# A change to a kernel

A Trainium2 kernel in Tile. Each change is traced through the code before it is run; then its result is given, and at the end why.

## The inputs

From the reference program:

~~~python
D_MODEL = 1024
BATCH = 1
SEQ = 128
DEPTH = 1
DEC_BATCH = 1
DEC_SEQ = 512
PAST_LEN = 256
GRID_W = 64
D_MIX = D_MODEL
D_RWKV = D_MIX // 2
HEAD_A = 64
N_HEADS_A = D_RWKV // HEAD_A
D_FNET = D_MIX // 4
N_FNET_GROUPS = 4
FNET_GW = D_FNET // N_FNET_GROUPS
D_POOL = D_MIX - D_RWKV - D_FNET
POOL_WINDOWS = (2, 4, 8, 16)
POOL_GW = D_POOL // len(POOL_WINDOWS)
DECAY_LORA = 64
AAA_LORA = 64
GATE_LORA = 128
N_DIR = 2
D_FF = 4 * D_MODEL
RMS_EPS = 1e-6
GN_EPS = 64e-5
R_OFF = 0
K_OFF = R_OFF + D_RWKV
V_OFF = K_OFF + D_RWKV
WD_OFF = V_OFF + D_RWKV
AD_OFF = WD_OFF + N_DIR * DECAY_LORA
GD_OFF = AD_OFF + N_DIR * AAA_LORA
SHIFT_END = GD_OFF + GATE_LORA
F_OFF = SHIFT_END
P_OFF = F_OFF + D_FNET
D_IN = P_OFF + D_POOL
kernel_name = "hybrid_rwkv7_fnet_pool_prefix_dit_step"
F32 = jnp.float32
_drawn_inputs = setup_inputs
def setup_inputs(seed: int = 0) -> dict:
    key = jax.random.key(seed)
    ks = jax.random.split(key, 32)
    nrm = lambda k, shape, s: jax.random.normal(k, shape, F32) * s
    D = D_MODEL
    return {
        "x_prompt": nrm(ks[0], (BATCH, SEQ, D), 1.0),
        "x_sample": nrm(ks[1], (DEC_BATCH, DEC_SEQ, D), 1.0),
        "state_wkv": nrm(ks[2], (DEC_BATCH, DEPTH, N_DIR, N_HEADS_A, HEAD_A, HEAD_A), 0.5),
        "c": nrm(ks[3], (DEC_BATCH, D), 1.0),
        "c_ctx": nrm(ks[4], (D,), 1.0),
        "w_ada": nrm(ks[5], (DEPTH, D, 6 * D), 0.5 * D ** -0.5),
        "b_ada": nrm(ks[6], (DEPTH, 6 * D), 0.02),
        "norm1_g": 1.0 + nrm(ks[7], (DEPTH, D), 0.05),
        "w_in": nrm(ks[8], (DEPTH, D, D_IN), D ** -0.5),
        "mu_shift": jax.random.uniform(ks[9], (DEPTH, SHIFT_END), F32),
        "w0": jax.random.uniform(ks[10], (DEPTH, N_DIR, D_RWKV), F32, -6.0, -1.0),
        "w_up": nrm(ks[11], (DEPTH, N_DIR, DECAY_LORA, D_RWKV), 0.1 * DECAY_LORA ** -0.5),
        "a0": nrm(ks[12], (DEPTH, N_DIR, D_RWKV), 0.1),
        "a_up": nrm(ks[13], (DEPTH, N_DIR, AAA_LORA, D_RWKV), 0.1 * AAA_LORA ** -0.5),
        "g_up": nrm(ks[14], (DEPTH, GATE_LORA, D_RWKV), GATE_LORA ** -0.5),
        "k_k": 0.85 + nrm(ks[15], (DEPTH, D_RWKV), 0.05),
        "k_a": 1.0 + nrm(ks[16], (DEPTH, D_RWKV), 0.05),
        "r_k": nrm(ks[17], (DEPTH, N_HEADS_A, HEAD_A), 0.1),
        "ln_x_w": 1.0 + nrm(ks[18], (DEPTH, D_RWKV), 0.05),
        "ln_x_b": nrm(ks[19], (DEPTH, D_RWKV), 0.02),
        "w_fnet": nrm(ks[20], (DEPTH, N_FNET_GROUPS, FNET_GW, FNET_GW), FNET_GW ** -0.5),
        "w_pool": nrm(ks[21], (DEPTH, len(POOL_WINDOWS), POOL_GW, POOL_GW), POOL_GW ** -0.5),
        "pool_scale": 1.0 + nrm(ks[22], (DEPTH, D_POOL), 0.05),
        "w_out": nrm(ks[23], (DEPTH, D_MIX, D), D_MIX ** -0.5),
        "norm2_g": 1.0 + nrm(ks[24], (DEPTH, D), 0.05),
        "w_ff1": nrm(ks[25], (DEPTH, D, D_FF), D ** -0.5),
        "w_ff2": nrm(ks[26], (DEPTH, D_FF, D), D_FF ** -0.5),
        "final_norm_g": 1.0 + nrm(ks[27], (D,), 0.05),
    }
def setup_inputs(seed=0):
    import zlib
    import numpy as np
    out = dict(_drawn_inputs(seed))
    spreads = {}
    factors = {'state_wkv': 6.341,
     'w_up': 6.604,
     'ln_x_w': 8.0,
     'ln_x_b': 48.388,
     'pool_scale': 8.0,
     'norm2_g': 4.065}
    for name, (base, spread) in spreads.items():
        noise = np.random.default_rng([zlib.crc32(name.encode()), seed]).standard_normal(out[name].shape)
        drawn = base * np.exp(spread * noise) if base else spread * noise
        out[name] = __import__('jax').numpy.asarray(drawn.astype(out[name].dtype))
    for name, factor in factors.items():
        out[name] = (out[name] * factor).astype(out[name].dtype)
    return out
~~~

## The kernel

This version passes the check below. Parts that the changes do not touch are left out, as marked.

~~~python
import math
from contextlib import ExitStack
import numpy as np
import concourse.bass as bass
import concourse.bacc as bacc
import concourse.tile as tile
from concourse import mybir
from concourse.bass_utils import run_bass_kernel_spmd
F32 = mybir.dt.float32
F32R = mybir.dt.float32r
BF16 = mybir.dt.bfloat16
AF = mybir.ActivationFunctionType
ALU = mybir.AluOpType
PSUM = bass.MemoryType.PSUM
P = 128
D = 1024
KB = 8
NP_ = 128
NS = 512
NT = NP_ + NS
HB = NT // 2
C = 64
NCH = NT // C
NJ = 4
DFF = 4096
K_OFF, V_OFF, WD_OFF, AD_OFF, GD_OFF, F_OFF, P_OFF = 512, 1024, 1536, 1664, 1792, 1920, 2176
DECAY = math.exp(-0.5)
F16 = mybir.dt.float16
HR = (slice(0, 64), slice(64, 128))
FB = 0.7
# ... lines 31 to 45 stand in the diff
LA = 2
LT = 4
# ... lines 48 to 60 left out
NPV = _n
def constants():
# ... lines 63 to 70 left out
        same = (s // (2 * m)) == (t // (2 * m))
# ... lines 72 to 88 left out
    c["dft_c"] = np.tile(np.concatenate([c6, -s6], 1), (2, 1)).astype(f)
# ... lines 90 to 92 left out
    rc = []
# ... lines 94 to 98 left out
def bc(ap, n):
    a = ap.unsqueeze(1)
    return a.broadcast_to([ap.shape[0], n, ap.shape[1]])
class Clock:
# ... lines 103 to 108 stand in the diff
        self.end = 0.0
    def cost(self, e, name, out, a, k):
        n = math.prod(out.shape[1:])
# ... lines 112 to 124 left out
        if e == "V" and name in ("tensor_scalar", "scalar_tensor_tensor") and a[0].space != PSUM and len(a) < 4:
            return 68.0 + 0.52 * n
        if e == "G" and name != "tensor_tensor":
            return 160.0 + 0.83 * n
        return self.FIXED[e] + self.RATE[e] * n
    def tile(self, x):
        t = x.tensor
        n = t.name
        if n not in self.done:
            self.done[n] = self.used[n] = 0.0, "P"
            m = getattr(t, "tag_meta", None)
            if m is not None:
                q = self.slots.setdefault(t.cap_key, [])
                q.append(n)
                b = t.bufs or m.bufs
                if len(q) > b:
                    self.done[n] = self.used[q[-1 - b]]
        return n
# ... lines 143 to 163 stand in the diff
        self.clock, self.key, self.eng = clock, key, eng
    def __getattr__(self, name):
        fn = getattr(self.eng, name)
        key = dict(S="A").get(self.key, "D") if name == "dma_start" else self.key
# ... lines 168 to 172 left out
    def __init__(self, gen, clock, ready=0.0, **kw):
        self.gen, self.clock, self.ready, self.state = gen, clock, ready, None
        self.__dict__.update(kw)
    def step(self):
        c = self.clock
        c.end = self.ready
        self.state = next(self.gen, "end")
        self.ready = c.end + 50.0
        if isinstance(self.state, (int, float)):
            self.ready += self.state
        elif hasattr(self.state, "tensor"):
            self.ready = c.done[self.state.tensor.name][0] + 50.0
        return self.state != "end"
def build(nc, tc, T):
    es = ExitStack()
    DRAM = bass.MemoryType.DRAM
    clock = Clock()
    V = Timed(clock, "V", nc.vector)
    S = Timed(clock, "S", nc.scalar)
    G = Timed(clock, "G", nc.gpsimd)
    PE = Timed(clock, "P", nc.tensor)
    dma = Timed(clock, "D", nc.sync).dma_start
    mm = PE.matmul
# ... lines 196 to 203 left out
    cp = es.enter_context(tc.tile_pool(name="cp", bufs=1))
    wp = es.enter_context(tc.tile_pool(name="wp", bufs=WB))
    dp = es.enter_context(tc.tile_pool(name="dp", bufs=1, space=DRAM))
    psb = es.enter_context(tc.tile_pool(name="psb", bufs=8, space=PSUM))
    def pm():
# ... lines 209 to 231 stand in the diff
        cols = (slice(0, HB), slice(HB, NT + extra))
# ... lines 233 to 241 stand in the diff
            w = wsplit(src, c0, hf, lo_eng)
            for i in range(4):
                gemm_kb(pss, w, a, 4 * hf + i, n == 0 and i == 0, n == len(halves) - 1 and i == 3, extra)
# ... lines 245 to 254 stand in the diff
    S.activation(sgm[:], cc[:], AF.Tanh, scale=0.5)
    V.tensor_scalar(sgm[:], sgm[:], 0.5, 0.5, op0=ALU.mult, op1=ALU.add)
    sil = cp.tile([P, KB, 32], F32, name="sil")
# ... lines 258 to 266 left out
    def ada_steps(k, pool, bufs, nk):
        for h in range(2):
            ps = pm()
            c0 = k * D + 512 * h
            for k2 in range(KB // nk):
                r = pool.tile([P, nk, 512], F32, tag="raw", name="raw", bufs=bufs)
                dma(r[:], T["w_ada"][nk * k2 * P:nk * (k2 + 1) * P, c0:c0 + 512].rearrange("(a p) n -> p a n", p=P))
# ... lines 274 to 282 stand in the diff
            for i in range(4):
                PE.transpose(ps2[:, i * P:(i + 1) * P], asb[:, i * P:(i + 1) * P], ident[:])
            yield
            ms = mod[:, 8 * k + 4 * h:8 * k + 4 * h + 4, :]
            V.tensor_reduce(ms, ps2[:].rearrange("p (n q c) -> p n c q", n=4, q=4)[:, :, 0:2, :], axis=mybir.AxisListType.X, op=ALU.add)
            V.tensor_tensor(ms, ms, pv("b_ada", 8 * k + 4 * h, 4).unsqueeze(2).broadcast_to([P, 4, 2]), op=ALU.add)
# ... lines 289 to 297 left out
    PCS = (slice(0, 512), slice(512, NT))
    mcs = ExitStack()
# ... lines 300 to 310 stand in the diff
    hw0 = const("hw0", [P, 16])
    XR = [[const(f"xr{d}{i}", [P, 2, C]) for i in range(3)] for d in range(2)]
    i2, ik, i16 = const("i2", [P, C]), const("ik", [P, C]), const("i16", [P, C], F16)
    th, adt, sg = const("th", [P, NT]), const("adt", [P, NT]), const("sg", [P, NT])
    acs = ExitStack()
    ap_ = acs.enter_context(tc.tile_pool(name="ap", bufs=1, side="right"))
    hh = ap_.tile([P, KB, NT], F32R, name="hhi")
    hl = ap_.tile([P, KB, NT], F32R, name="hlo")
    act1 = (hh, hl)
    pads = [ap_.tile([P, NT + 4], F32, name=f"pad{i}") for i in range(NPAD)]
    xin = [T["x_prompt"]] + [T["x_sample"][i * P:(i + 1) * P] for i in range(4)]
    with tc.tile_pool(name="xp", bufs=1) as xp:
# ... lines 323 to 332 left out
        for t in range(5):
# ... lines 334 to 339 left out
            for q in range(2):
                ps = pm()
                for i in range(4):
                    kb = 4 * q + i
                    PE.transpose(ps[:, i * P:(i + 1) * P], xt[t][:, kb * P:(kb + 1) * P], ident[:])
                S.copy(xT[:, 4 * q:4 * q + 4, t * P:(t + 1) * P], ps[:].rearrange("p (a b) -> p a b", a=4))
        for kb in range(KB):
            for i, cs in SEG:
# ... lines 348 to 358 stand in the diff
    V.tensor_scalar(hmu[:], pv("mu_shift", 0, 15), 0.5, None, op0=ALU.mult)
    V.tensor_scalar(omu[:], pv("mu_shift", 0, 15), -1.0, 1.0, op0=ALU.mult, op1=ALU.add)
# ... lines 361 to 375 left out
    fpd = [dp.tile([P, NT], F32, name=f"fpd{i}") for i in range(4)]
    ycd = [dp.tile([P, NT], F32, name=f"ycd{i}") for i in range(8)]
    ukd = [[dp.tile([P, NT], F32, name=f"ukd{j}{i}") for i in range(3)] for j in range(NJ)]
# ... lines 379 to 383 left out
    def shift_a(mi, pp, q):
        G.tensor_tensor(q[:, 0:NP_], pp[:, 0:NP_], pp[:, 2:NP_ + 2], op=ALU.add)
        G.tensor_tensor(q[:, NP_:NT], pp[:, NP_ + 2:NT + 2], pp[:, NP_ + 4:NT + 4], op=ALU.add)
        G.tensor_scalar(q[:], q[:], hmu[:, mi:mi + 1], None, op0=ALU.mult)
    def shift_b(mi, pp, q, out):
        om = omu[:, mi:mi + 1]
        V.scalar_tensor_tensor(out[:, 0:NP_], pp[:, 1:1 + NP_], om, q[:, 0:NP_], op0=ALU.mult, op1=ALU.add)
        V.scalar_tensor_tensor(out[:, NP_:NT], pp[:, NP_ + 3:NT + 3], om, q[:, NP_:NT], op0=ALU.mult, op1=ALU.add)
    def proj(col, mi, out, q):
        pp = pads[npad[0] % len(pads)]
        npad[0] += 1
        evac(gemm(w_in, col, act1, V), pp)
        shift_a(mi, pp, q)
        shift_b(mi, pp, q, out)
    def mm2(lhsT, rhs):
        r = []
        for cs in PCS:
            ps = pm()
            w = cs.stop - cs.start
            mm(ps[:, 0:w], lhsT, rhs[:, cs], start=True, stop=True)
            r.append((cs, ps[:, 0:w]))
# ... lines 405 to 415 stand in the diff
        for fb in range(2):
            ps = pm()
            for g in range(2):
                R = HR[g]
                for s_ in range(2):
                    mm(ps[R, s_ * C:(s_ + 1) * C], dftc[R, s_ * C:(s_ + 1) * C], wfn[R, fb, :], start=True, stop=True)
            yield
# ... lines 423 to 431 stand in the diff
                ps = pm()
                mm(ps[:, 0:256], f[:, t * P:(t + 1) * P], cw[:, fb, :, :].rearrange("p a b -> p (a b)"), start=True, stop=True)
# ... lines 434 to 436 left out
            ps = pm()
            for s_ in range(2):
                mm(ps[:, 0:P], gt[:, 0, s_, :], dftp[:, s_ * P:(s_ + 1) * P], start=s_ == 0, stop=s_ == 1)
# ... lines 440 to 452 stand in the diff
            V.tensor_tensor(y[:, NP_:NP_ + H1], pss[0][:, 0:H1], sn[:], op=ALU.add)
            V.tensor_tensor(y[:, NP_ + H1:NT][:, ::-1], pss[0][:, 1:H1 - 1], sn[:, 1:H1 - 1], op=ALU.subtract)
            yield
            S.dma_start(ycd[4 + fb][:], y[:])
    def pool_mix(fp):
# ... lines 458 to 470 stand in the diff
            x3 = x[:, NP_:NT].rearrange("p (a b) -> p a b", b=C)
            def doubling(shape, n, src, sl, tag):
                def new():
                    return fp.tile(shape, F32, tag=tag, name=tag, bufs=2)
# ... lines 475 to 507 left out
            S.dma_start(ycd[6 + pb][:], x[:])
    mp = mcs.enter_context(tc.tile_pool(name="mp", bufs=1))
# ... lines 510 to 531 stand in the diff
        yield
        A = tmp("sq")
        V.tensor_copy(A.rearrange("p (a b) -> p a b", b=C), st[:, 10:20].unsqueeze(2).broadcast_to([P, 10, C]))
# ... lines 535 to 542 left out
        return r
    def begin(j):
# ... lines 545 to 554 stand in the diff
        sq = tmp("sq")
        S.activation(sq, k[:], AF.Square, scale=pv("k_k", j))
        yield
        nkk = mp.tile([P, NT], F32, tag="nkk", name="nkk", bufs=2)
        rr = yield from rsq_bcast(sq, ALU.max, 1e-24, ALU.mult, 1.0)
        for cs, ps in rr:
            V.scalar_tensor_tensor(nkk[:, cs], k[:, cs], nkk_[:, j:j + 1], ps, op0=ALU.mult, op1=ALU.mult)
        c["nkk"] = nkk
        c["kds"] = mp.tile([P, NT], F32, tag="kds", name="kds", bufs=2)
        c["y"] = mp.tile([P, NT], F32, tag="y", name="y", bufs=2)
        vt = mp.tile([P, 5, 2, C], F32, tag="vt", name="vt", bufs=2)
        for p0, np_ in ((0, 3), (3, 2)):
            ps = pm()
            for a in range(np_):
                for i in range(2):
                    ch = 2 * (p0 + a) + 1 - i
                    mm(ps[HR[i], a * P:(a + 1) * P], v[:, ch * C:(ch + 1) * C], ident[:], start=True, stop=True)
            yield
            S.copy(vt[:, p0:p0 + np_].rearrange("p a h c -> p (a h c)"), ps[:, 0:np_ * P])
# ... lines 574 to 585 stand in the diff
    aux, preps, side, slow, gemms = queues = [[] for _ in range(5)]
    then = []
    def task(gen, ready=None, **kw):
        return Task(gen, clock, clock.end if ready is None else ready, **kw)
    def step(q):
        t = q[0]
        if not t.step():
            q.remove(t)
            if q and q is not gemms:
                q[0].ready = max(q[0].ready, t.ready)
    tail = [None]
# ... lines 597 to 602 stand in the diff
            if loads:
                c0, hf = loads.pop(0)
                return wsplit(w_in, c0, hf, V)
        w = load()
        for j, i, off, mi in blocks:
            pss = [pm(), pm()]
            for hf in range(2):
# ... lines 610 to 624 stand in the diff
                def finish(i=i, u=u):
                    yield
                    S.dma_start(fpd[i][:], u[:])
            else:
                pp = pads[npad[0] % len(pads)]
# ... lines 630 to 640 stand in the diff
                        ready.add(j)
            aux.append(task(finish()))
            yield
    ready = {0}
    def prep(c, d, g, pool, out):
# ... lines 646 to 650 left out
        n2 = n // 2
# ... lines 652 to 654 left out
        def gtmp(tag, bufs=1):
            return mp.tile([P, 4 * C], F32, tag=tag, name=tag, bufs=bufs)[:, 0:w]
# ... lines 657 to 660 left out
        ps = pm()
        mm(ps[:, 0:w], wup[rows, js], th[rows, cs], start=True, stop=True)
        t0 = gtmp("t0")
        S.activation(t0, ps[:, 0:w], AF.Tanh, scale=0.5, bias=hw0[:, 4 * d + j:4 * d + j + 1])
        yield
        ps = pm()
        mm(ps[:, 0:w], aup[rows, js], adt[rows, cs], start=True, stop=True)
        ta = gtmp("t4")
# ... lines 669 to 678 left out
        kd = gtmp("t5")
# ... lines 680 to 692 stand in the diff
        if d == 0:
            V.tensor_tensor(AR[:, 0, 0:n, 1:C], n3[:, :, 1:C], P3[:, :, 0:C - 1], op=ALU.mult)
# ... lines 695 to 702 left out
        if c0 not in c["kdone"]:
            c["kdone"].add(c0)
            G.tensor_scalar(c["kds"][:, cs], kd, 1.0, None, op0=ALU.mult)
        else:
# ... lines 707 to 714 stand in the diff
        c0 = chs[0]
        w = n * C
        cs = slice(c0 * C, c0 * C + w)
        def gtile(shape, tag, dt=F32, bufs=None):
            return pool.tile([P] + list(shape), dt, tag=tag, name=tag, **(dict(bufs=bufs) if bufs else {}))
        def s4(ap):
            return ap.rearrange("p (a t b) -> p a t b", t=2, b=C)
        def v4(ps, wd, m=n):
            return ps[:, 0:m * wd].rearrange("p (a b) -> p a b", b=wd)
        EB = gtile([2, 4, 3 * C], "EB")
        BKc = BK[:].rearrange("p a s b -> p (a s b)")
        for h in range(2):
            ps = pm()
            for l in range(n):
# ... lines 729 to 762 stand in the diff
            for h in range(2):
                for i in range(2):
# ... lines 765 to 796 stand in the diff
            l, h = 2 * (u // 2) + i, u % 2
            mm(ps[R, u * C:(u + 1) * C], EB[R, h, l, 0:C], XF[R, 0, u, :], start=True, stop=True)
# ... lines 799 to 801 left out
        ps = pm()
        for u, i, R in units():
# ... lines 804 to 807 left out
        ps = pm()
        for u, i, R in units():
            l2, h = u // 2, u % 2
            mm(ps[R, u * P:(u + 1) * P], YF[R, u, :], AMV[R, l2, 2 * h:2 * h + 2, :].rearrange("p a b -> p (a b)"), start=True, stop=True)
# ... lines 812 to 818 stand in the diff
                mm(ps[:, l * P:(l + 1) * P], oop[:, l // 2, l % 2, h * P:(h + 1) * P], EB[:, h, l, C:3 * C], start=True, stop=True)
            R, Ro = HR[h], HR[1 - h]
# ... lines 821 to 857 left out
        if g == 0:
            x = c[d]["x"]
# ... lines 860 to 866 stand in the diff
        if c0 not in c["ydone"]:
# ... lines 868 to 873 left out
        pss = mm2(bones[:], y)
        yield
        for cs, ps in pss:
# ... lines 877 to 883 left out
        pss = yield from rsq_bcast(sq, ALU.mult, 1.0 / C, ALU.add, 64e-5)
        for cs, ps in pss:
            V.scalar_tensor_tensor(y[:, cs], y[:, cs], pv("ln_x_w", j), ps, op0=ALU.mult, op1=ALU.mult)
        bo = tmp("sq")
        pss = mm2(bones[:], kds)
        yield
        for cs, ps in pss:
            V.tensor_tensor(bo[:, cs], ps, c["v"][:, cs], op=ALU.mult)
        V.scalar_tensor_tensor(y[:], y[:], pv("ln_x_b", j), bo, op0=ALU.add, op1=ALU.add)
        pss = mm2(gup[:, P * j:P * j + P], sg)
        yield
        for cs, ps in pss:
# ... lines 896 to 898 left out
    def run_groups(todo):
        todo, left, active, prepared, begun = list(todo), {}, [], [], {0}
        chained = [0.0, 0.0]
# ... lines 902 to 907 stand in the diff
            yield from prep(ctx[j], d, g, tok, out)
            prepared.append((j, g, d, tok, out[0], clock.end))
        def gemm_step():
            t = clock.free["P"]
            step(gemms)
            spent[0] += clock.free["P"] - t
        while todo or active or prepared or preps:
            now = clock.free["P"]
            while todo and not preps and tokens and len(prepared) < LA and todo[0][0] in ctx:
                j = todo[0][0]
                preps.append(task(one_prep(*todo.pop(0)), ctx[j]["at"]))
            for j in range(1, NJ):
# ... lines 920 to 934 stand in the diff
            able = [a for n, a in enumerate(active) if not (a.state == "chain" and any(b.d == a.d for b in active[:n]))]
# ... lines 936 to 967 stand in the diff
                        yield from post(ctx[j])
                        done.add(j)
                    side.append(task(close()))
        while any(queues):
            for q in queues:
# ... lines 973 to 985 stand in the diff
    def side_pool(name, fn):
        with tc.tile_pool(name=name, bufs=1, side="right") as fp:
# ... lines 988 to 994 left out
    def out_half():
        w = wsplit(w_out, 0, 1, V)
        for b in range(KB):
            pss = [pm(), pm()]
# ... lines 999 to 1006 stand in the diff
    late = {}
    es2 = ExitStack()
    def prepare_out():
        rx = es2.enter_context(tc.tile_pool(name="rx", bufs=1, side="right"))
        ra = mcs.enter_context(tc.tile_pool(name="ra", bufs=1, side="right"))
        x1 = late["x1"] = rx.tile([P, KB, NT], F32, name="x1")
        mh = late["mh"] = ra.tile([P, 4, NT], F32R, name="mh")
# ... lines 1014 to 1027 stand in the diff
                for i in range(4):
                    PE.transpose(ps[:, i * P:(i + 1) * P], x[:, (4 * q + i) * P:(4 * q + i + 1) * P], ident[:])
                yield
                S.copy(x1[:, 4 * q:4 * q + 4, t * P:(t + 1) * P], ps[:].rearrange("p (a b) -> p a b", a=4))
# ... lines 1032 to 1038 stand in the diff
            yield from prepare_out()
        slow.append(task(more()))
# ... lines 1041 to 1049 left out
    with tc.tile_pool(name="fc", bufs=1) as fc:
# ... lines 1051 to 1058 left out
        with tc.tile_pool(name="mo", bufs=1) as mo:
# ... lines 1060 to 1062 left out
                yc = mo.tile([P, NT], F32, tag="yc", name="yc2", bufs=4)
# ... lines 1064 to 1094 left out
        with tc.tile_pool(name="ffp", bufs=1) as ffp:
# ... lines 1096 to 1114 left out
        with tc.tile_pool(name="op", bufs=2) as op:
# ... lines 1116 to 1159 left out
    T = {}
    for k, v in arrays.items():
        T[k] = nc.dram_tensor(k, v.shape, mybir.dt.from_np(v.dtype), kind="ExternalInput").ap()
    for k, s in OUTS.items():
        T[k] = nc.dram_tensor(k, s, F32, kind="ExternalOutput").ap()
# ... lines 1165 to 1169 left out
~~~

## The check

Each version is built for the chip and then run in the instruction-level simulator with its race detector on. The run must end, and the outputs must be finite and agree with the reference within bounds. A version can fail by a data race, a semaphore race, a deadlock, NaN or inf, wrong values, a read of memory that it has not written, or a refusal by the build. The simulator fills memory that was never written with NaN and refuses most reads of bytes that still belong to an earlier tile. Tile gives a tile its slot at its first write; tiles of one tag take their slots in the order in which the code first writes them, while other ready work may be reordered; a deadlock over slots is found when the kernel is built.

## Change 1, to the kernel above

~~~diff
--- before.py
+++ after.py
@@ -31,15 +31,25 @@
 FC = 0.2
 ADAR = 6
 DN = 256
-BL = 600.0
-MR = 0.2
-GAP = 150.0
-DGAP = 300.0
+NA = 512
+UG = 4
+URG = 0.5
+RB = 2
+NW = 4
+GDP = 3
+BL = 3000.0
+MR = 0.15
+GAP = 50.0
+DGAP = 100.0
+EPS = 50.0
+BP = 3000.0
+BE = 0.0
+GE = 100.0
 LATS = {a + b: 60.0 if a == b else 100.0 for a in "PVSGAD" for b in "PVSGAD"}
 SL = 0.5
 WB = 3
 NPAD = 1
-FPO = 3
+FPO = 4
 TA = 4
 SR = 0.5
 PR = 0.7
@@ -103,6 +113,8 @@
     FIXED = dict(V=68.0, S=51.0, G=155.0, P=0.0)
     RATE = dict(V=1.04, S=0.83, G=2.1, P=0.0)
     DMA = 2200.0
+    BW = 180.0
+    BWL = 100.0
     def __init__(self):
         self.free = dict.fromkeys("PVSGD", 0.0)
         self.done, self.used, self.slots = {}, {}, {}
@@ -143,21 +155,25 @@
     def note(self, e, name, out, a, k):
         rd = [self.tile(x) for x in list(a) + list(k.values()) if hasattr(x, "tensor")]
         outs = [self.tile(x) for x in (out, k.get("accum_out")) if x is not None]
-        at = self.free["S" if e == "A" else "P" if e == "D" else e]
+        at = self.free["S" if e == "A" else e]
         for n in rd + outs:
             t, src = self.done[n]
             at = max(at, t + (LATS[src + e[0]] if src != e else 0.0))
         if e in "AD":
-            t = at + self.DMA
+            b = math.prod(out.shape) * 4
+            t = at + self.DMA + b / self.BWL
             if e == "A":
                 self.free["S"] = at + 60.0
+            else:
+                self.free["D"] = at + b / self.BW
         else:
             t = self.free[e] = at + self.cost(e, name, out, a, k)
         for n in outs:
             self.done[n] = t, e
         for n in rd + outs:
             self.used[n] = max(self.used[n], (t, e))
-        self.end = max(self.end, t)
+        if e != "A":
+            self.end = max(self.end, t)
         return at, t
 class Timed:
     def __init__(self, clock, key, eng):
@@ -209,23 +225,23 @@
         return psb.tile([P, 512], F32, tag="b", name="pb")
     ident = cp.tile([P, P], F32, name="ident")
     dma(ident[:], T["ident"])
-    ccr = cp.tile([16, P], F32, name="ccr")
-    dma(ccr[:], T["cc"])
-    prr = cp.tile([NPV, P], F32, name="prr")
-    dma(prr[:], T["params"])
+    ccr = wp.tile([P, 4, P], F32, tag="raw", name="ccr", bufs=RB)[0:16, 0, :]
+    dma(ccr, T["cc"])
+    prr = wp.tile([P, 4, P], F32, tag="raw", name="prr", bufs=RB)[0:NPV, 0, :]
+    dma(prr, T["params"])
     w_in = T["w_in"].rearrange("(kb p) n -> p kb n", p=P)
     w_out = T["w_out"].rearrange("(kb p) n -> p kb n", p=P)
     w_ff1 = T["w_ff1"].rearrange("(kb p) n -> p kb n", p=P)
     w_ff2 = T["w_ff2"].rearrange("(q kb p) n -> q p kb n", kb=KB, p=P)
     def wsplit(src, c0, hf, lo_eng):
-        r = wp.tile([P, 4, P], F32, tag="raw", name="raw")
+        r = wp.tile([P, 4, P], F32, tag="raw", name="raw", bufs=RB)
         dma(r[:], src[:, 4 * hf:4 * hf + 4, c0:c0 + P])
         hi = wp.tile([P, 4, P], F32R, tag="whi", name="whi")
         lo = wp.tile([P, 4, P], F32R, tag="wlo", name="wlo")
         S.copy(hi[:], r[:])
         lo_eng.tensor_tensor(lo[:], r[:], hi[:].bitcast(F32), op=ALU.subtract)
         return hi, lo
-    def gemm_kb(pss, w, a, kb, first, last, extra=0):
+    def gemm_steps(pss, w, a, kb, first, last, extra=0):
         hi, lo = w
         ah, al = a
         k4 = kb % 4
@@ -233,9 +249,16 @@
         for h, cs in enumerate(cols):
             n = cs.stop - cs.start
             mm(pss[h][:, :n], hi[:, k4, :], ah[:, kb, cs], start=first, stop=False)
+            yield
             mm(pss[h][:, :n], hi[:, k4, :], al[:, kb, cs], start=False, stop=False)
+            yield
         for h, cs in enumerate(cols):
             mm(pss[h][:, :cs.stop - cs.start], lo[:, k4, :], ah[:, kb, cs], start=False, stop=last)
+            if h == 0:
+                yield
+    def gemm_kb(*args):
+        for _ in gemm_steps(*args):
+            pass
     def gemm(src, c0, a, lo_eng, halves=(0, 1), extra=0):
         pss = [pm(), pm()]
         for n, hf in enumerate(halves):
@@ -245,10 +268,10 @@
         return pss
     prm = cp.tile([P, NPV], F32, name="prm")
     ps0 = pm()
-    PE.transpose(ps0[:, 0:NPV], prr[:], ident[:NPV, :NPV])
+    PE.transpose(ps0[:, 0:NPV], prr, ident[:NPV, :NPV])
     V.tensor_copy(prm[:], ps0[:, 0:NPV])
     ps0 = pm()
-    PE.transpose(ps0[:, 0:16], ccr[:], ident[:16, :16])
+    PE.transpose(ps0[:, 0:16], ccr, ident[:16, :16])
     cc = cp.tile([P, 16], F32, name="ccol")
     V.tensor_copy(cc[:], ps0[:, 0:16])
     sgm = cp.tile([P, 16], F32, name="sgm")
@@ -274,9 +297,10 @@
                 for i in range(nk):
                     kb = nk * k2 + i
                     q = 32 * (kb % 4)
-                    mm(ps[q:q + 32, :], sil[:, kb, :], r[:, i, :], start=(kb < 4), stop=(kb >= 4), tile_position=(0, q))
-                yield
-            asb = wp.tile([P, 512], F32, tag="raw", name="asb")
+                    for n in range(0, 512, NA):
+                        mm(ps[q:q + 32, n:n + NA], sil[:, kb, :], r[:, i, n:n + NA], start=(kb < 4), stop=(kb >= 4), tile_position=(0, q))
+                        yield
+            asb = wp.tile([P, 512], F32, tag="raw", name="asb", bufs=RB)
             V.tensor_copy(asb[:], ps[:])
             yield
             ps2 = pm()
@@ -300,11 +324,11 @@
     mc = mcs.enter_context(tc.tile_pool(name="mc", bufs=1))
     def const(name, shape, dt=F32):
         return mc.tile(shape, dt, name=name)
-    cmask = const("cmask", [P, 2, P])
+    cmask = const("cmask", [P, 2, P], BF16)
     lmask = const("lmask", [P, 2, len(LEVELS), C], BF16)
     bones = const("bones", [P, P])
     hsel = const("hsel", [P, 2])
-    rmask = const("rmask", [P, 4 * C])
+    rmask = const("rmask", [P, 4 * C], BF16)
     wup, aup, gup = const("wup", [P, 512]), const("aup", [P, 512]), const("gup", [P, 512])
     hmu, omu = const("hmu", [P, 15]), const("omu", [P, 15])
     nkk_, hka, oka = const("nkkc", [P, 4]), const("hka", [P, 4]), const("oka", [P, 4])
@@ -348,11 +372,11 @@
                 S.activation(hh[:, kb, cs], xT[:, kb, cs], AF.Identity, scale=gs1[:, kb, i:i + 1], bias=mcol(0, kb, i))
                 V.tensor_scalar(xT[:, kb, cs], xT[:, kb, cs], gs1[:, kb, i:i + 1], mcol(0, kb, i), op0=ALU.mult, op1=ALU.add)
             V.tensor_tensor(hl[:, kb, :], xT[:, kb, :], hh[:, kb, :].bitcast(F32), op=ALU.subtract)
-    dma(cmask[:], T["cmask"])
+    G.dma_start(cmask[:], T["cmask"])
     G.dma_start(lmask[:], T["lmask"])
     dma(bones[:], T["bones"])
     dma(hsel[:], T["hsel"])
-    dma(rmask[:], T["rmask"].broadcast_to([P, 4 * C]))
+    G.dma_start(rmask[:], T["rmask"].broadcast_to([P, 4 * C]))
     dma(wup[:], T["w_up"])
     dma(aup[:], T["a_up"])
     dma(gup[:], T["g_up"])
@@ -405,11 +429,11 @@
         return r
     def fnet(fp):
         dftc = fp.tile([P, P], F32, name="dftc")
-        dma(dftc[:], T["dft_c"])
+        S.dma_start(dftc[:], T["dft_c"])
         dftp = fp.tile([P, 2 * P], F32, name="dftp")
-        dma(dftp[:], T["dft_p"])
+        S.dma_start(dftp[:], T["dft_p"])
         wfn = fp.tile([P, 2, C], F32, name="wfn")
-        dma(wfn[:], T["w_fnet"].rearrange("(b g) c d -> (g c) b d", g=2))
+        S.dma_start(wfn[:], T["w_fnet"].rearrange("(b g) c d -> (g c) b d", g=2))
         cw = fp.tile([P, 2, 2, P], F32, name="cw")
         G.memset(cw[:], 0.0)
         yield
@@ -423,9 +447,16 @@
             for g in range(2):
                 R = HR[g]
                 S.copy(cw[R, fb, :, g * C:(g + 1) * C], ps[R, 0:P].rearrange("p (a b) -> p a b", b=C))
+        dss = []
+        def load(t):
+            dss.append(fp.tile([P, 2 * H1], F32, tag="ds", name="ds", bufs=2))
+            S.dma_start(dss[-1][:], T["dft_s"][t * P:(t + 1) * P, :])
+        H1 = NS // 2 + 1
+        load(0)
+        load(1)
         for fb in range(2):
-            f = fp.tile([P, NT], F32, tag="f", name="f")
-            dma(f[:], fpd[fb][:])
+            f = fp.tile([P, NT], F32, tag="f", name="f", bufs=2)
+            S.dma_start(f[:], fpd[fb][:])
             yield
             gt = fp.tile([P, 5, 2, P], F32, tag="gt", name="gt")
             for t in range(5):
@@ -440,13 +471,13 @@
             yield
             S.copy(y[:, 0:NP_], ps[:, 0:P])
             pss = [pm(), pm()]
-            H1 = NS // 2 + 1
             for t in range(4):
-                ds_ = fp.tile([P, 2 * H1], F32, tag="ds", name="ds", bufs=2)
-                dma(ds_[:], T["dft_s"][t * P:(t + 1) * P, :])
+                ds_ = dss.pop(0)
                 for s_ in range(2):
                     mm(pss[s_][:, 0:H1], gt[:, 1 + t, s_, :], ds_[:, s_ * H1:(s_ + 1) * H1], start=t == 0, stop=t == 3)
                     yield
+                if t < 2 or fb == 0:
+                    load((t + 2) % 4)
             sn = fp.tile([P, H1], F32, tag="sn", name="sn")
             S.copy(sn[:], pss[1][:, 0:H1])
             yield
@@ -458,13 +489,13 @@
         wpl = fp.tile([P, 2, P], F32, name="wpl")
         G.memset(wpl[:], 0.0)
         for g in range(2):
-            dma(wpl[64 * g:64 * g + 64, :, 64 * g:64 * g + 64], T["w_pool"].rearrange("(b g) c d -> g c b d", g=2)[g])
+            S.dma_start(wpl[64 * g:64 * g + 64, :, 64 * g:64 * g + 64], T["w_pool"].rearrange("(b g) c d -> g c b d", g=2)[g])
         for pb in range(2):
-            x = fp.tile([P, NT], F32, tag="px", name="px")
-            dma(x[:], fpd[2 + pb][:])
-            rc = fp.tile([P, NT], F32, tag="rc", name="rc")
+            x = fp.tile([P, NT], F32, tag="px", name="px", bufs=2)
+            S.dma_start(x[:], fpd[2 + pb][:])
+            rc = fp.tile([P, NT], F32, tag="rc", name="rc", bufs=2)
             for g in range(2):
-                dma(rc[64 * g:64 * g + 64, :], T["rcnt"][2 * pb + g:2 * pb + g + 1, :].broadcast_to([64, NT]))
+                S.dma_start(rc[64 * g:64 * g + 64, :], T["rcnt"][2 * pb + g:2 * pb + g + 1, :].broadcast_to([64, NT]))
             yield
             wmax = 4 ** (pb + 1)
             hw = wmax // 2
@@ -510,22 +541,22 @@
     def tmp(tag, w=NT, bufs=1):
         return mp.tile([P, NT], F32, tag=tag, name=tag, bufs=bufs)[:, 0:w]
     def loras():
-        for off, mi, out in ((WD_OFF, 12, th), (AD_OFF, 13, adt), (GD_OFF, 14, sg)):
-            proj(off, mi, out, ap_.tile([P, NT], F32, tag="shq", name="shq"))
+        proj(WD_OFF, 12, th, th)
         S.activation(th[:], th[:], AF.Tanh)
-        S.activation(sg[:], sg[:], AF.Tanh, scale=0.5)
-        V.tensor_scalar(sg[:], sg[:], 0.5, 0.5, op0=ALU.mult, op1=ALU.add)
+        for _ in begin(0):
+            pass
+        proj(AD_OFF, 13, adt, adt)
     KRV = ((K_OFF, 4), (0, 0), (V_OFF, 8))
     def krv(j):
         for i, (off, mi) in enumerate(KRV):
-            u = ap_.tile([P, NT], F32, tag="u", name="u", bufs=2)
-            proj(off + P * j, mi + j, u, ap_.tile([P, NT], F32, tag="shq", name="shq"))
+            u = ap_.tile([P, NT], F32, tag="shq", name="shq", bufs=2)
+            proj(off + P * j, mi + j, u, u)
             dma(ukd[j][i][:], u[:])
     def rsq_bcast(sq, op0, s1, op1, s2):
         ps = pm()
         for t in range(5):
             mm(ps[:, 2 * t:2 * t + 2], sq[:, t * P:(t + 1) * P], hsel[:], start=True, stop=True)
-        yield
+            yield
         st = mp.tile([P, 20], F32, tag="st", name="st", bufs=2)
         V.tensor_scalar(st[:, 0:10], ps[:, 0:10], s1, s2, op0=op0, op1=op1)
         G.tensor_tensor(st[:, 10:20], st[:, 0:10], half[:, 0:10], op=ALU.pow)
@@ -545,10 +576,10 @@
         c = dict(j=j, ydone=set(), kdone=set())
         for i, n in enumerate("krv"):
             c[n] = mp.tile([P, NT], F32, tag="u" + n, name=n, bufs=2)
-            dma(c[n][:], ukd[j][i][:])
+            S.dma_start(c[n][:], ukd[j][i][:])
         for d in range(2):
             s = mp.tile([P, C], F32, tag="s0", name="s0", bufs=4)
-            dma(s[:], T["state"][d, P * j:P * j + P, :])
+            S.dma_start(s[:], T["state"][d, P * j:P * j + P, :])
             c[d] = dict(s0=s)
         yield
         k, v = c["k"], c["v"]
@@ -574,12 +605,19 @@
         c["vt"] = vt
         c["at"] = clock.end + 300.0
         ctx[j] = c
-    def make_oops(pool, n, tag):
-        r = [pool.tile([P, 2, 2, 4 * C], F32, name=f"oop{tag}{i}", bufs=1) for i in range(n)]
-        for o in r:
-            for i in range(2):
-                V.memset(o[HR[1 - i], :, i, 0:C], 0.0)
-                V.memset(o[HR[1 - i], :, i, 3 * C:4 * C], 0.0)
+    def make_sets(pool, n, tag):
+        r = []
+        for i in range(n):
+            o = pool.tile([P, 2, 2, 4 * C], F32, name=f"oop{tag}{i}", bufs=1)
+            for q in range(2):
+                V.memset(o[HR[1 - q], :, q, 0:C], 0.0)
+                V.memset(o[HR[1 - q], :, q, 3 * C:4 * C], 0.0)
+            bd = []
+            for x in range(3):
+                b = pool.tile([P, 4, P], F16, name=f"bd{tag}{i}{x}", bufs=1)
+                G.memset(b[:], 0.0)
+                bd.append(b)
+            r.append((o, bd))
         return r
     nxr = [0, 0]
     ctx, slots, tokens = {}, [], []
@@ -597,6 +635,7 @@
     lm2 = lmask[:].rearrange("p a b c -> p (a b c)")
     def in_rest():
         blocks = [(j, i, off + P * j, mi + j) for j in range(1, NJ) for i, (off, mi) in enumerate(KRV)]
+        blocks.insert(GDP, (-1, 0, GD_OFF, 14))
         blocks[FPO:FPO] = [(None, i, (F_OFF, F_OFF + P, P_OFF, P_OFF + P)[i], None) for i in range(4)]
         loads = [(b[2], hf) for b in blocks for hf in range(2)]
         def load():
@@ -610,15 +649,16 @@
                 for k4 in range(4):
                     if k4 == 1:
                         w2 = load()
-                    gemm_kb(pss, w, act1, 4 * hf + k4, hf + k4 == 0, hf == 1 and k4 == 3)
+                    for _ in gemm_steps(pss, w, act1, 4 * hf + k4, hf + k4 == 0, hf == 1 and k4 == 3):
+                        yield w[1]
                     if k4 != 3:
-                        yield
+                        yield w[1]
                 w = w2
                 if hf == 0:
-                    yield
+                    yield w[1]
             while aux:
                 step(aux)
-            u = ap_.tile([P, NT], F32, tag="u", name="u", bufs=2)
+            u = sg if j == -1 else ap_.tile([P, NT], F32, tag="shq", name="shq", bufs=2)
             if j is None:
                 for h in range(2):
                     S.copy(u[:, HALF[h]], pss[h][:, 0:HB])
@@ -630,11 +670,14 @@
                 npad[0] += 1
                 evac(pss, pp)
                 def finish(j=j, i=i, mi=mi, pp=pp, u=u):
-                    q = ap_.tile([P, NT], F32, tag="shq", name="shq")
-                    shift_a(mi, pp, q)
+                    shift_a(mi, pp, u)
                     yield
-                    shift_b(mi, pp, q, u)
+                    shift_b(mi, pp, u, u)
                     yield
+                    if j == -1:
+                        S.activation(sg[:], sg[:], AF.Tanh, scale=0.5)
+                        V.tensor_scalar(sg[:], sg[:], 0.5, 0.5, op0=ALU.mult, op1=ALU.add)
+                        return
                     S.dma_start(ukd[j][i][:], u[:])
                     yield 3000
                     if i == 2:
@@ -680,13 +723,13 @@
         V.tensor_scalar(kd, ta, hka[:, j:j + 1], oka[:, j:j + 1], op0=ALU.mult, op1=ALU.add)
         G.tensor_tensor(kd, kd, k[:, cs], op=ALU.mult)
         yield
-        IP = gtmp("t3")
+        IP = gtmp("t0")
         S.activation(IP, L, AF.Exp, scale=-1.0)
-        V.tensor_scalar(ta, ta, -0.5, -0.5, op0=ALU.mult, op1=ALU.add)
+        G.tensor_scalar(ta, ta, -0.5, -0.5, op0=ALU.mult, op1=ALU.add)
         V.tensor_tensor(ta, ta, nkk[:, cs], op=ALU.mult)
         yield
         P3, n3 = c3(Pt), c3(nkk[:, cs])
-        pc = pool.tile([P, 4], F32, tag="pc", name="pc")
+        pc = pool.tile([P, 4], F32, tag="pc", name="pc", bufs=8)
         AR = pool.tile([P, 2, 4, C], F32, tag="AR", name="AR")
         BK = pool.tile([P, 2, 4, C], F32, tag="BK", name="BK")
         G.tensor_scalar(pc[:, 0:n], P3[:, :, C - 1 if d == 0 else 0], 1.0, None, op0=ALU.mult)
@@ -707,8 +750,9 @@
             G.tensor_tensor(c["kds"][:, cs], c["kds"][:, cs], kd, op=ALU.add)
         yield
         out.append((pc, AR, BK))
-    def group(c, d, g, pool, oops, pc, AR, BK):
+    def group(c, d, g, pool, own, pc, AR, BK):
         j, vt = c["j"], c["vt"]
+        oop, (NB, XTa, XTb) = own
         chs = GROUPS[d][g]
         n = len(chs)
         n2 = n // 2
@@ -729,34 +773,36 @@
                 mm(ps[:, l * P:(l + 1) * P], BKc[HR[h], l * P:(l + 1) * P], AR[HR[h], :, l, :], start=True, stop=True)
             V.tensor_tensor(EB[:, h, 0:n, 0:P], v4(ps, P), bc(cmask[:, d, :], n), op=ALU.mult)
         yield
-        N16 = gtile([2, 2, C], "N16", F16)
+        U = n2 * 2
         for i in range(2):
             R = HR[i]
-            V.tensor_tensor(N16[R, 0:n2].rearrange("p a h b -> p h a b"), EB[R, :, i:n:2, 0:C],
+            V.tensor_tensor(NB[R, 0:U, i * C:(i + 1) * C].rearrange("p (a h) b -> p h a b", h=2), EB[R, :, i:n:2, 0:C],
                             i2[R].unsqueeze(1).unsqueeze(1).broadcast_to([64, 2, n2, C]), op=ALU.add)
         ps = pm()
         for l in range(n):
             PE.transpose(ps[:, l * P:(l + 1) * P], BKc[:, l * P:(l + 1) * P], ident[:])
         S.copy(EB[:, :, 0:n, P:3 * C], ps[:, 0:n * P].rearrange("p (l h b) -> p h l b", h=2, b=C))
-        W1 = gtile([2, 2, 4, C], "W1")
+        W1 = gtile([2, 2, 4, C], "W1", bufs=NW)
         AMV, XF = W1[:, 0], W1[:, 1]
         ps = pm()
         for l2 in range(n2):
             PE.transpose(ps[:, l2 * P:(l2 + 1) * P], AR[:, 0, 2 * l2:2 * l2 + 2, :].rearrange("p a b -> p (a b)"), ident[:])
         S.copy(AMV[:, 0:n2, 0::3, :], s4(ps[:, 0:n2 * P]))
         yield
-        U = n2 * 2
-        N4 = N16[:].rearrange("p a h b -> p (a h) b")
         def units():
             for u in range(U):
                 for i in range(2):
                     yield u, i, HR[i]
-        XY = gtile([2, 4, C], "XY", F16)
+        def diag(lhs, rhs, o=0):
+            for u in range(U):
+                mm(ps[:, (o + u) * C:(o + u + 1) * C], lhs[:, u, :], rhs(u), start=True, stop=True)
+        X = gtile([4, C], "X", F16)
+        XT, XN = XTa, XTb
         ps = pm()
-        for u, i, R in units():
-            mm(ps[R, u * C:(u + 1) * C], N4[R, u, :], i16[R, :], start=True, stop=True)
-        V.tensor_tensor(XY[:, 0, 0:U, :], v4(ps, C, U), bc(lmask[:, d, 0, :], U), op=ALU.mult)
-        G.tensor_tensor(XY[:, 1, 0:U, :], N4[:, 0:U, :], bc(lmask[:, 1 - d, 0, :], U), op=ALU.mult)
+        diag(NB, lambda u: i16[:])
+        V.tensor_tensor(X[:, 0:U, :], v4(ps, C, U), bc(lmask[:, d, 0, :], U), op=ALU.mult)
+        G.tensor_tensor(XT[:, 0:U, :].rearrange("p u (t c) -> p u t c", c=C), NB[:, 0:U, :].rearrange("p u (t c) -> p u t c", c=C),
+                        lmask[:, 1 - d, 0, :].unsqueeze(1).unsqueeze(1).broadcast_to([P, U, 2, C]), op=ALU.mult)
         yield
         ps = pm()
         for l2 in range(n2):
@@ -765,32 +811,31 @@
                     o = (2 * l2 + h) * C
                     mm(ps[HR[i], o:o + C], EB[HR[1 - i], h, 2 * l2 + i, 0:C], vt[HR[1 - i], c0 // 2 + l2, h, :], start=True, stop=True)
         S.copy(AMV[:, 0:n2, 1:3, :], s4(ps[:, 0:n2 * P]))
-        oop = oops.pop(0)
-        oops.append(oop)
         for i in range(2):
             S.dma_start(oop[HR[1 - i], 0:n2, i, C:3 * C], vt[HR[1 - i], c0 // 2:c0 // 2 + n2].rearrange("p a h b -> p a (h b)"))
         for li in range(1, len(LEVELS)):
             last = li == len(LEVELS) - 1
             ps = pm()
-            for u, i, R in units():
-                mm(ps[R, u * C:(u + 1) * C], N4[R, u, :], XY[R, 0, u, :], start=True, stop=True)
+            diag(NB, lambda u: X[:, u, :])
             p1 = gtile([4, C], "P1", F16)
             V.tensor_tensor(p1[:, 0:U, :], v4(ps, C, U), bc(lmask[:, d, li, :], U), op=ALU.mult)
             yield
             ps = pm()
+            diag(XT, lambda u: p1[:, u, :])
             for u, i, R in units():
-                mm(ps[R, u * C:(u + 1) * C], XY[R, 1, u, :], p1[R, u, :], start=True, stop=True)
-            for u, i, R in units():
-                mm(ps[R, (U + u) * C:(U + u + 1) * C], p1[R, u, :], XY[R, 1, u, :], start=True, stop=True)
+                mm(ps[R, (U + u) * C:(U + u + 1) * C], p1[R, u, :], XT[R, u, i * C:(i + 1) * C], start=True, stop=True)
             if not last:
-                XY = gtile([2, 4, C], "XY", F16)
-                S.copy(XY[:, :, 0:U, :], ps[:, 0:2 * U * C].rearrange("p (x u b) -> p x u b", x=2, b=C))
+                X = gtile([4, C], "X", F16)
+                XT, XN = XN, XT
+                S.copy(X[:, 0:U, :], v4(ps, C, U))
+                for i, R in enumerate(HR):
+                    S.copy(XT[R, 0:U, i * C:(i + 1) * C], ps[R, U * C:2 * U * C].rearrange("p (u b) -> p u b", b=C))
             else:
                 S.copy(XF[:, :, 0:U, :], ps[:, 0:2 * U * C].rearrange("p (x u b) -> p x u b", x=2, b=C))
                 Y16 = gtile([4, C], "Y16", F16)
                 V.tensor_copy(Y16[:, 0:U, :], ps[:, U * C:2 * U * C].rearrange("p (u b) -> p u b", b=C))
             yield
-        XI = gtile([4, C], "XI")
+        XI = gtile([4, C], "XI", bufs=1)
         V.scalar_tensor_tensor(XI[:, 0:U, :], XF[:, 0, 0:U, :], -RS, bc(ik[:], U), op0=ALU.mult, op1=ALU.add)
         ps = pm()
         for u, i, R in units():
@@ -812,7 +857,7 @@
         for i in range(2):
             S.copy(oop[HR[i], 0:n2, i, :], ps[HR[i], 0:U * P].rearrange("p (a b) -> p a b", b=2 * P))
         yield
-        OO = gtile([2, 4, P], "W1")
+        OO = gtile([2, 4, P], "W1", bufs=NW)
         for h in range(2):
             ps = pm()
             for l in range(n):
@@ -860,7 +905,7 @@
             ps = pm()
             for q in range(2):
                 mm(ps[HR[q], 0:C], x[HR[q], q, :], ident[HR[q], HR[q]], start=True, stop=True)
-            so = gtile([C], "so")
+            so = gtile([C], "so", bufs=1)
             S.copy(so[:], ps[:, 0:C])
             dma(T["out_state"][d, P * j:P * j + P, :], so[:])
         y = c["y"]
@@ -902,6 +947,10 @@
         for j, g, d in todo:
             left[j] = left.get(j, 0) + 1
         spent = [0.0]
+        used = [0.0, 0.0]
+        late_g = False
+        t0 = max(clock.free.values())
+        clock.free = dict.fromkeys(clock.free, t0)
         def one_prep(j, g, d):
             tok = tokens.pop(0)
             out = []
@@ -920,15 +969,19 @@
                 if j not in begun and j in ready and (j == 1 or j - 2 in done):
                     begun.add(j)
                     side.append(task(begin(j), now))
-            while prepared and slots:
+            while prepared and slots and len(active) < NW:
                 j, g, d, tok, ops, at = prepared.pop(0)
                 sl = slots.pop(0)
                 active.append(task(group(ctx[j], d, g, *sl, *ops), at, slot=sl, j=j, d=d, tok=tok))
             if then and tail[0].state == "end" and not aux:
                 then.pop(0)()
-            if max(clock.free["V"], clock.free["S"]) <= now + BL:
-                for q in queues[:4]:
-                    if q and q[0].ready <= now:
+            urgent = [q for q in (side, aux) if q and not any(x[0] in ctx for x in todo) and todo]
+            lim = now + (BP if not prepared else BL)
+            if preps and preps[0].ready <= now + BE and max(clock.free["V"], clock.free["S"]) <= lim:
+                step(preps)
+            elif max(clock.free["V"], clock.free["S"]) <= now + (BP if urgent else BL):
+                for q in (aux, side, slow):
+                    if q and q[0].ready <= now + BE:
                         step(q)
                         break
             now = clock.free["P"]
@@ -936,32 +989,44 @@
             for a in able:
                 if a.state == "chain":
                     a.ready = max(a.ready, chained[a.d])
-            if gemms and (spent[0] < MR * now or not able):
+            ahead = sum(1 for x in todo if x[0] in ctx) + len(preps) + len(prepared)
+            nxt = [x[0] for x in todo if x[0] not in ctx]
+            was, late_g = late_g, bool(nxt) and nxt[0] not in ready and ahead <= UG
+            if late_g and not was:
+                used = [0.0, 0.0]
+            if gemms and (late_g and used[0] < URG * used[1] or spent[0] < MR * (now - t0)):
+                t = clock.free["P"]
+                gemm_step()
+                used[0] += clock.free["P"] - t
+                used[1] += clock.free["P"] - t
+                continue
+            if not able:
+                live = [q for q in queues if q]
+                if live:
+                    q = min(live, key=lambda q: max(q[0].ready, now))
+                    step(q)
+                continue
+            a = min(able, key=lambda a: max(a.ready, now + EPS))
+            gap = a.ready - now
+            if gap > GAP and gemms and gemms[0].ready <= now + GE:
                 gemm_step()
                 continue
-            if not able:
-                live = [q for q in queues[:4] if q]
-                if live:
-                    step(min(live, key=lambda q: q[0].ready))
-                continue
-            a = min(able, key=lambda a: max(a.ready, now))
-            gap = a.ready - now
-            if gap > GAP:
-                if gemms:
-                    gemm_step()
+            if gap > DGAP:
+                mm(pm()[:, 0:DN], lm2[:, 0:P], lm2[:, 0:DN], start=True, stop=True)
+                if gap > 2 * DGAP:
                     continue
-                if gap > DGAP:
-                    mm(pm()[:, 0:DN], lm2[:, 0:P], lm2[:, 0:DN], start=True, stop=True)
             inner = a.state
+            t = clock.free["P"]
             a.step()
+            used[1] += clock.free["P"] - t
             if a.state == "chain":
                 tokens.append(a.tok)
+                slots.append(a.slot)
             if inner == "chain" or getattr(a, "inchain", False):
                 a.inchain = True
                 chained[a.d] = a.ready
             if a.state == "end":
                 active.remove(a)
-                slots.append(a.slot)
                 left[a.j] -= 1
                 if left[a.j] == 0:
                     def close(j=a.j):
@@ -973,13 +1038,10 @@
                 if q:
                     step(q)
     done = set()
+    krv(0)
     loras()
-    krv(0)
-    for _ in begin(0):
-        pass
     def open_slots(pool, n, tag, ptok, ntok):
-        p = (pool, make_oops(pool, n, tag))
-        slots.extend([p] * n)
+        slots.extend((pool, x) for x in make_sets(pool, n, tag))
         tokens.extend([ptok] * ntok)
     pA = mcs.enter_context(tc.tile_pool(name="pA", bufs=3))
     open_slots(pA, 3, "a", mcs.enter_context(tc.tile_pool(name="qA", bufs=TA)), TA)
@@ -999,8 +1061,9 @@
             for k4 in range(4):
                 if k4 == 1 and b + 1 < KB:
                     w2 = wsplit(w_out, (b + 1) * P, 1, V)
-                gemm_kb(pss, w, (late["mh"], late["ml"]), k4, k4 == 0, k4 == 3)
-                yield
+                for _ in gemm_steps(pss, w, (late["mh"], late["ml"]), k4, k4 == 0, k4 == 3):
+                    yield w[1]
+                yield w[1]
             w = w2
             for h in range(2):
                 gated(late["x1"][:, b, :], pss[h], h, 2, b, late["x1"][:, b, :])
@@ -1014,14 +1077,14 @@
         ml = late["ml"] = ra.tile([P, 4, NT], F32R, name="ml")
         for kb in range(4):
             yc = ra.tile([P, NT], F32, tag="xq", name="yc", bufs=2)
-            dma(yc[:], ycd[4 + kb][:])
+            S.dma_start(yc[:], ycd[4 + kb][:])
             yield
             S.copy(mh[:, kb, :], yc[:])
             yield
             V.tensor_tensor(ml[:, kb, :], yc[:], mh[:, kb, :].bitcast(F32), op=ALU.subtract)
         for t in range(5):
             x = ra.tile([P, D], F32, tag="xq", name="xq", bufs=2)
-            dma(x[:], xin[t])
+            S.dma_start(x[:], xin[t])
             yield
             for q in range(2):
                 ps = pm()
@@ -1032,7 +1095,7 @@
         gemms.append(task(out_half()))
     def second():
         acs.close()
-        gemms.extend(task(ada_steps(k, wp, None, 1)) for k in (2, 4, 3, 5))
+        gemms.extend(task(ada_steps(k, wp, RB, 1)) for k in (2, 4, 3, 5))
         def more():
             yield from side_pool("fp", fnet)
             yield from side_pool("fp2", pool_mix)
~~~

### Trace

**1. Hunks in order.**
- Scheduling constants change, `FPO` from 3 to 4; `RB = 2`, `NW = 4`, `GDP = 3` are new.
- `Clock.note` gets a DMA queue time and no longer advances `end` on "A".
- `ccr` and `prr` move to `wp` tag `raw`; `raw` has 2 slots.
- `gemm_steps` becomes a generator.
- `ada_steps` loops over `NA` columns and yields per matmul.
- `cmask` and `rmask` become BF16, loaded by `G.dma_start`.
- `fnet` prefetches `ds`; several loads move to `S.dma_start`; `f`, `px`, `rc` get 2 slots.
- `loras`, `krv` and `in_rest` shift in place; `sg` is produced by an `in_rest` block.
- `make_sets` adds zeroed F16 tiles per slot. `IP` uses `t0`; `pc` has 8 slots.
- `group` uses block-diagonal `NB`, `XT`; `W1` has 4 slots, `XI` and `so` one.
- The `run_groups` policy changes; a slot returns at "chain".

**2. `raw` slots.** `ccr` takes slot 0 and `prr` slot 1, 2048 bytes per partition each. The reads are `PE.transpose(ps0[:, 0:NPV], prr, ...)` and the one on `ccr`, over exactly the written partitions, 0:NPV and 0:16. A third raw tile waits only for those transposes, which need their own loads and `ident`. In ada, r0 to r7 are consumed one by one and `asb` follows r7; one gemm task runs at a time. No cycle arises.

**3. gemm generator.** For kb=0 the order is hi·ah, hi·al on half 0, the same on half 1, then lo·ah on both. `start=first` sits only on the first matmul of each bank, and `stop=last` on the last. Other work interleaved at the yields gets its own `pm()` tile, hence its own bank, so the Trainium skill's warning that a second first-flag matmul clears a group's bits does not apply. `gemm` passes `extra` positionally and `*args` accepts it.

Can `w[1]` meet `None`? On the last block, hf=1, `load()` returns None into `w2`; `w` keeps the old pair until `w = w2`, and `if hf == 0: yield w[1]` is then false. `out_half` leaves a stale pair, which is not None.

**4. ada.** With NA=512 the inner loop makes one trip with columns 0:512. kb 0..3 start quadrants 0, 32, 64, 96 and kb 4..7 add to them, as before.

**5. BF16 masks.** A dtype cast during DMA is tied to GpSimd in the Trainium skill, and both loads use `G.dma_start`. The mask values stand in left-out lines.

**6. In-place shifts.** `proj(WD_OFF, 12, th, th)`: `shift_a` writes sums of `pp` into th and scales them; `shift_b` computes `pp*om + q` into the same elements. `in1` and `out` coincide exactly, with no offset, so each element is read before it is replaced. `u` in `krv` works the same way; two `shq` slots cover one draining to `ukd` and one filling. `krv(0)` now precedes `loras()`, which calls `begin(0)`, so `ukd[0]` is written before it is loaded.

**7. Who writes `sg` before `post` reads it?** Blocks are three for j=1, then `(-1, 0, GD_OFF, 14)` at index 3, then four fpd blocks at index 4. `finish` does the shifts, tanh and the affine, then returns before `ukd[j]`. The reader is `mm2(gup[...], sg)`, late in `post`. No printed condition makes `close` wait for that block. Before it stand 4·48 = 192 matmuls. j=1 groups need the first 144, and `late_g` forces those while j=0 still runs. The remaining 48 can come from gaps over 50 ns, the 15 % share, `late_g` while it holds and the branch with `able` empty, while `post(0)` first passes `mm2`, `rsq_bcast` with five yields, and a second `mm2`. The tracing order is fixed but depends on clock values that cannot be formed here; the order looks favourable, not proved.

**8. fnet prefetch.** `H1` is set before `load(0)`. For fb=0, t=0 pops ds0 and loads 2; t=1 loads 3; t=2 loads 0; t=3 loads 1. fb=1 pops 0, 1, loads 2, 3, and stops. Each third load follows both matmuls of the popped tile, so two slots suffice and the index matches `gt[:, 1 + t]`.

**9. Block-diagonal math.** `NB[R, 0:U, i*C:(i+1)*C]` rearranged `(a h) -> h a` gives u = 2a+h, the old order, [64,2,n2,64] on both sides. Off-diagonal blocks come from `G.memset(b[:], 0.0)` and are never written otherwise except by `XT = NB*mask`, which keeps zero. `diag(NB, i16)` sums 128 rows, and the zero half removes the other head.

Level 1: `diag(XT, p1)` fills columns 0:256 for U=4, the R matmuls columns 256:512; one 2 KiB bank. Then XT becomes XTb, written only on diagonal blocks, whose other blocks are zero from the memset. Level 2 returns to XTa. The last level copies to `XF` as before.

**10. Slots at "chain".** A new group may take `oop` and `bd` while the old waits. `OO` is formed by matmuls from `oop` and `EB`, and `W1` has NW=4 slots for carrying it. Each group holds one W1 at a time, since AMV's last printed read precedes `OO`; four active fit. `pc`: at most four tokens outstanding plus four active, 8. Lines 821 to 857 are left out, so a later read of `oop` is not visible. `tokens.append` already fires once there, hence so does the slot.

**11. `XI` with one slot, `IP` on `t0`.** XI_B waits for XI_A's readers; those need only A's earlier results. The t0 lifetime ends in left-out lines 669 to 678; `exp` reads `L`, and its tag is not printed.

**12. Space.** pA grows: bd +9 KiB, W1 +4, XI −2, N16 −1.5, XY to X −1.5, so −0.5: +7.5 KiB. Reductions: raw 2, ccr/prr 1, masks 1, u/shq 2.5, and t3 1 if nothing else uses it: 7.5 KiB. Besides that `pc` adds little. The full total cannot be formed.

**13. Driver loop.** With `able` empty, active is empty as well, and `live` is stepped. Dummy matmuls advance `free["P"]`, so gaps shrink.

**14. Weighing.** No certain fault is found. The riskiest new access is the `sg` read in `post`, which block position 3 and the long run of `post` before its gate matmul make late enough, though no guard proves it; an unwritten read (G) would be the failure. Next come space (H) and a slot cycle (D). The forecast is a pass.

Verdict before the run: it passes the check (chance of passing: 74 in 100).

### Result

The version passed the check.

## Why change 1 passed

A near version deadlocked:

~~~text
DeadlockException: Deadlock detected!
Tile pc_2981 (needed by I-2984, InstTensorScalarPtr from kernel.py::185) is waiting for a slot of tag 'pc' (without tag= or offset=, a tile's tag is its name) of pool 'qA' (bufs=4); all of that tag's slots are held by pc_1832, pc_2242, pc_2450, pc_2731.
Tile raw_3208 (needed by I-3209, InstDMACopy from kernel.py::185) is waiting for a slot of tag 'raw' (without tag= or offset=, a tile's tag is its name) of pool 'wp' (bufs=2); all of that tag's slots are held by raw_3136, raw_3175.
If the tiles on a line above must be live at the same time, raise bufs= for their tag or give some of them another tag.
[cut]
~~~

From that version to this one (the hunks that bear on the fault; 8 others are left out):

~~~diff
--- before.py
+++ after.py
@@ -720,5 +730,5 @@
         yield
         P3, n3 = c3(Pt), c3(nkk[:, cs])
-        pc = pool.tile([P, 4], F32, tag="pc", name="pc")
+        pc = pool.tile([P, 4], F32, tag="pc", name="pc", bufs=8)
         AR = pool.tile([P, 2, 4, C], F32, tag="AR", name="AR")
         BK = pool.tile([P, 2, 4, C], F32, tag="BK", name="BK")
~~~

The easiest place to break was the `pc` tag of the token pool. `prep` writes `pc`, and the group carries it as an argument into its chain. `tokens.append(a.tok)` runs already when `a.state == "chain"`, so a new `prep` can start while earlier groups remain active. With this change `slots.append(a.slot)` runs there too, so `len(active) < NW` lets four groups be active, not only as many as pA's three slots.

From the printed limits, four active groups plus at most two prepared or in preparation (`len(prepared) < LA`, `not preps`) make six live `pc` tiles. `bufs=8` covers that; the pool's default of four does not.

The near version had the default. Its message says `pc_2981` waits on pool 'qA' (bufs=4), all four slots held by `pc_1832`, `pc_2242`, `pc_2450`, `pc_2731`. `bufs=8` is the line that answers that wait. The rule comes from the message: tiles live together need enough slots of their tag. Later `pc` reads lie in left-out lines, so that the holders still awaited their chains is likely. The `raw` wait is likely a follower: `raw` keeps `bufs=2` in both versions. The other edits are not printed and may also move the tracing order, and `bufs=8` alone was not run.

On a chip. No chip run of this version is shown, and a pass in the simulator leaves that open.

The trace in hindsight. Step 10 decided it: "at most four tokens outstanding plus four active, 8" is a sound upper bound, though `LA = 2` and `NW = 4` give six. Step 14 nevertheless put `sg` first and a slot cycle last, while the near version's run shows the slot cycle was the live risk.

Step 7 is false in "Before it stand 4·48 = 192 matmuls": three blocks, 144 matmuls, stand before it; 192 counts its own 48. Its "`rsq_bcast` with five yields" also undercounts: at least one more `yield` stands before `A = tmp("sq")`. Step 9 is false in "the zero half removes the other head": the partition halves hold the two chunks of a pair (`l, h = 2 * (u // 2) + i, u % 2`), so the zero half removes the other chunk; its conclusion stands. Step 12's "Besides that `pc` adds little" omits the second slots of `f`, `px` and `rc`, 2560 bytes per partition each, in side pools.

The pass settles the doubts about `sg` order, space and slot cycles for this build. Steps 5, 7, 10, 11 and 12 leaned on left-out lines.

To carry over. When a change returns a work slot or token before its group ends, count for each tag the tiles still held by active groups plus those already prepared, and compare that with the tag's `bufs`.
